# A change to a kernel

A Trainium2 kernel in Tile. Each change is traced through the code before it is run; then its result is given, and at the end why.

## The inputs

From the reference program:

~~~python
D_MODEL = 1024
BATCH = 1
SEQ = 256
DEPTH = 2
CTX_LEN = 256
GRID_W = 64
HEAD_DIM = 64
ROPE_BASE = 10000.0
BLOCK = 128
A_HEADS = 8
A_KV = 2
WINDOW = 128
B_HEADS = 8
B_KV = 2
LRU_WIDTH = D_MODEL
LRU_BLOCKS = 16
LRU_BLOCK_DIM = LRU_WIDTH // LRU_BLOCKS
CONV_W = 4
LRU_C = 8.0
D_FF = 4 * D_MODEL
N_BRANCH = 3
ALPHA = (2 * DEPTH) ** 0.25
BETA = (8 * DEPTH) ** -0.25
LN_EPS = 1e-5
RMS_EPS = 1e-6
NEG_INF = -1e30
IN_COLS = (A_HEADS + 2 * A_KV + B_HEADS + 2 * B_KV) * HEAD_DIM + 2 * LRU_WIDTH + N_BRANCH * D_MODEL
kernel_name = "hybrid_parallel_gated_dit_block"
_drawn_inputs = setup_inputs
def setup_inputs(seed: int = 0) -> dict:
    key = jax.random.key(seed)
    ks = jax.random.split(key, 32)
    f32 = jnp.float32
    L = DEPTH
    bd = LRU_BLOCK_DIM
    def nrm(k, shape, scale):
        return jax.random.normal(k, shape, f32) * scale
    u = jax.random.uniform(ks[17], (L, 2, LRU_WIDTH), f32, 0.9, 0.999)
    p = u ** (1.0 / LRU_C)
    c_lam = jnp.log(p) - jnp.log1p(-p)
    return {
        "x": nrm(ks[0], (BATCH, SEQ, D_MODEL), 1.0),
        "c": nrm(ks[1], (BATCH, D_MODEL), 1.0),
        "ctx": nrm(ks[2], (BATCH, CTX_LEN, D_MODEL), 1.0),
        "c_ctx": nrm(ks[3], (D_MODEL,), 1.0),
        "w_ada": nrm(ks[4], (L, D_MODEL, 6 * D_MODEL), D_MODEL ** -0.5),
        "b_ada": nrm(ks[5], (L, 6 * D_MODEL), 0.02),
        "w_in": nrm(ks[6], (L, D_MODEL, IN_COLS), D_MODEL ** -0.5),
        "a_sink": nrm(ks[7], (L, A_HEADS), 0.5),
        "b_q_gain": 1.0 + nrm(ks[8], (L, HEAD_DIM), 0.02),
        "b_k_gain": 1.0 + nrm(ks[9], (L, HEAD_DIM), 0.02),
        "c_conv_w": nrm(ks[10], (L, CONV_W, LRU_WIDTH), CONV_W ** -0.5),
        "c_conv_b": nrm(ks[11], (L, LRU_WIDTH), 0.02),
        "c_wr": nrm(ks[12], (L, 2, LRU_BLOCKS, bd, bd), bd ** -0.5),
        "c_br": nrm(ks[13], (L, 2, LRU_WIDTH), 0.02),
        "c_wi": nrm(ks[14], (L, 2, LRU_BLOCKS, bd, bd), bd ** -0.5),
        "c_bi": nrm(ks[15], (L, 2, LRU_WIDTH), 0.02),
        "c_lam": c_lam,
        "w_br_a": nrm(ks[18], (L, A_HEADS * HEAD_DIM, D_MODEL), BETA * (A_HEADS * HEAD_DIM) ** -0.5),
        "w_br_b": nrm(ks[19], (L, B_HEADS * HEAD_DIM, D_MODEL), BETA * (B_HEADS * HEAD_DIM) ** -0.5),
        "w_br_c": nrm(ks[20], (L, LRU_WIDTH, D_MODEL), BETA * LRU_WIDTH ** -0.5),
        "w_out": nrm(ks[21], (L, D_MODEL, D_MODEL), BETA * D_MODEL ** -0.5),
        "ln1_g": 1.0 + nrm(ks[22], (L, D_MODEL), 0.02),
        "ln1_b": nrm(ks[23], (L, D_MODEL), 0.02),
        "w_ff1": nrm(ks[24], (L, D_MODEL, D_FF), D_MODEL ** -0.5),
        "w_ff2": nrm(ks[25], (L, D_FF, D_MODEL), BETA * D_FF ** -0.5),
        "ln2_g": 1.0 + nrm(ks[26], (L, D_MODEL), 0.02),
        "ln2_b": nrm(ks[27], (L, D_MODEL), 0.02),
    }
def setup_inputs(seed=0):
    import zlib
    import numpy as np
    out = dict(_drawn_inputs(seed))
    spreads = {}
    factors = {'a_sink': 179.496,
     'b_q_gain': 30.032,
     'b_k_gain': 29.766,
     'c_conv_b': 3.864,
     'c_br': 51.4,
     'c_bi': 25.645}
    for name, (base, spread) in spreads.items():
        noise = np.random.default_rng([zlib.crc32(name.encode()), seed]).standard_normal(out[name].shape)
        drawn = base * np.exp(spread * noise) if base else spread * noise
        out[name] = __import__('jax').numpy.asarray(drawn.astype(out[name].dtype))
    for name, factor in factors.items():
        out[name] = (out[name] * factor).astype(out[name].dtype)
    return out
~~~

## The kernel

This version passes the check below. Parts that the changes do not touch are left out, as marked.

~~~python
from collections import deque
from contextlib import ExitStack
import concourse.bass as bass
import concourse.tile as tile
from concourse import mybir
from concourse._compat import with_exitstack
F32 = mybir.dt.float32
F32R = mybir.dt.float32r
AF = mybir.ActivationFunctionType
ALU = mybir.AluOpType
AX = mybir.AxisListType
D = 1024
KD = D // 128
SEQ = 256
T = 2 * SEQ
DEPTH = 2
HD = 64
FF = 4 * D
ALPHA = (2 * DEPTH) ** 0.25
LN_EPS = 1e-5
RMS_EPS = 1e-6
CTX, LAT = slice(0, SEQ), slice(SEQ, T)
BOTH = slice(0, T)
COL = dict(qA=0, kvA=512, qB=768, kvB=1280, xr=1536, yr=2560, g=3584)
VEC = {}
def _vec_layout():
    groups = [[("b_ada", 96)],
# ... lines 28 to 30 left out
    for gi, grp in enumerate(groups):
        r = 0
        for n, k in grp:
            VEC[n] = (gi, r, k, gi * 128 + r)
            r += k
    return groups
_VEC_GROUPS = _vec_layout()
class Kern:
    def __init__(self, tc, es, a):
        self.tc, self.nc, self.a = tc, tc.nc, a
        ec = es.enter_context
        self.pc = ec(tc.tile_pool(name="const", bufs=1))
        self.pl = ec(tc.tile_pool(name="layer", bufs=2))
# ... lines 44 to 49 stand in the diff
        self.pe = 0.0
        self.flags = set()
        self.bg = deque()
        self.bg_next = 0.0
        self.hi_act = True
    def g(self, name, dt=F32, shape=(128, T)):
        return self.pg.tile(list(shape), dt, tag="g", name=name)
    def ps(self, name):
        return self.pp.tile([128, 512], F32, tag="ps", name=name)
    def sm(self, name, n):
        return self.psm.tile([128, n], F32, tag="sm", name=name)
    def mm(self, out, lhsT, rhs, start, stop, cost=None, **kw):
        n = rhs.free_size()
        self.pe += cost if cost is not None else max(n * 0.42, 107)
        self.nc.tensor.matmul(out, lhsT, rhs, start=start, stop=stop, **kw)
    def tp(self, out, in_):
        if in_.dtype != F32:
            in_ = in_.bitcast(F32)
        self.pe += 107
        self.nc.tensor.transpose(out, in_, self.ident)
    def copy(self, eng, out, in_):
        if eng == "a":
            self.nc.scalar.copy(out, in_)
        elif eng == "v":
            self.nc.vector.tensor_copy(out, in_)
        else:
            self.nc.gpsimd.tensor_copy(out, in_)
    def split(self, hi, lo, src, eng="a"):
        self.copy(eng, hi, src)
        self.nc.vector.tensor_tensor(lo, src, hi.bitcast(F32), op=ALU.subtract)
# ... lines 80 to 82 left out
    def vr(self, name, i, n):
        c = VEC[name][3] + i
        return self.vt[:, c:c + n]
    def plan_units(self):
        a, U = self.a, []
        def cols(w, c0, r0=0, k=KD):
            return w[r0:r0 + 128 * k, c0:c0 + 256].rearrange("(k p) c -> p k c", p=128)
        for l in range(DEPTH):
            win = a["w_in"][l]
            order = [("xr", 0), ("xr", 1), ("yr", 0), ("yr", 1)] if l else [("xr", 0), ("yr", 0), ("xr", 1), ("yr", 1)]
            for n, b in order + [("xr", 2), ("yr", 2), ("xr", 3), ("yr", 3)]:
                U.append(((l, n, b), cols(win, COL[n] + 256 * b), KD))
            for n in ("kvA", "kvB"):
                U.append(((l, n), cols(win, COL[n]), KD))
            for n, gr in (("qA", 0), ("qA", 1), ("qB", 0), ("qB", 1)):
                U.append(((l, n, gr), cols(win, COL[n] + 256 * gr), KD))
            for j, br in enumerate("abc"):
# ... lines 100 to 105 stand in the diff
            f1 = lambda q: [((l, "f1", q, n), cols(a["w_ff1"][l], 1024 * q + 256 * n), KD) for n in range(4)]
            f2 = lambda q: [((l, "f2", q, n), cols(a["w_ff2"][l], 256 * n, 1024 * q), KD) for n in range(4)]
            U += f1(0) + f1(1) + f2(0) + f1(2) + f2(1) + f1(3) + f2(2) + f2(3)
        self.units = U
        self.u_dma = self.u_split = 0
        self.u_cur = -1
        self.raw, self.wt = {}, {}
        self.pieces = deque()
    def emit_dma(self, upto):
        while self.u_dma <= min(upto, len(self.units) - 1):
            i = self.u_dma
            _, src, k = self.units[i]
            raw = self.pr.tile([128, KD, 256], F32, tag="raw", name="raw")
            self.nc.sync.dma_start(out=raw[:, 0:k, :], in_=src)
            self.raw[i] = raw
            self.u_dma += 1
    def queue_split(self, i):
        if i >= len(self.units) or i < self.u_split:
            return
        assert i == self.u_split
        self.u_split += 1
        k = self.units[i][2]
        whi = self.pw.tile([128, KD, 256], F32R, tag="w", name="whi")
        wlo = self.pw.tile([128, KD, 256], F32R, tag="w", name="wlo")
        self.wt[i] = (whi, wlo)
        raw = self.raw.pop(i)
        for p in range(0, k, 2):
            def piece(p=p):
                self.split(whi[:, p:p + 2, :], wlo[:, p:p + 2, :], raw[:, p:p + 2, :],
                           "a" if self.hi_act else "v")
            self.pieces.append(piece)
    def flush_pieces(self):
        while self.pieces:
            self.pieces.popleft()()
    def take(self, key, prefetch=True):
# ... lines 141 to 153 stand in the diff
        self.ada_step()
        self.emit_dma(i + 2)
        self.queue_split(i + 1)
        self.emit_dma(i + 3 if not self.ada_q else i + 2)
        self.n_tick = 0
    def tick(self):
        self.n_tick += 1
        if self.pieces and self.n_tick % 3 == 1:
            self.pieces.popleft()()
        if self.bg and self.pe >= self.bg_next:
            self.bg_step()
    def bg_step(self):
        cost, f = self.bg.popleft()
        f()
        self.bg_next = self.pe + cost
# ... lines 169 to 199 stand in the diff
        pt = self.ps("ps_adaT")
# ... lines 201 to 247 stand in the diff
                    for s, src in ((0, a["c_ctx"]), (1, a["c"].rearrange("o d -> (o d)"))):
                        nc.scalar.dma_start(out=t[r + 8 * s:r + 8 * s + 8, :], in_=src.rearrange("(k p) -> k p", p=128))
                else:
                    src = a[n]
                    names = " ".join("abc"[:len(src.shape) - 1])
                    nc.scalar.dma_start(out=t[r:r + k, :],
                                        in_=src.rearrange(f"{names} (k p) -> ({names} k) p", p=128))
            vrow.append(t)
# ... lines 256 to 262 stand in the diff
            p = self.ps("ps_vec")
            nc.tensor.transpose(p[:, 0:n], t[0:n, :], self.ident[0:n, 0:n])
            nc.vector.tensor_copy(self.vt[:, 128 * gi:128 * gi + n], p[:, 0:n])
            if gi == 2:
                self.silu = pc.tile([128, KD, 32], F32, name="silu")
                nc.vector.memset(self.silu, 0.0)
                cc = self.vr("cc", 0, 16)
                sg = self.sm("sg", 16)
                nc.scalar.activation(sg, cc, AF.Sigmoid)
                nc.vector.tensor_tensor(self.silu[:, :, 0:2].rearrange("p k s -> p s k"),
                                        cc.rearrange("p (s k) -> p s k", s=2),
                                        sg.rearrange("p (s k) -> p s k", s=2), op=ALU.mult)
        self.x = []
        for k in range(KD):
            p = self.ps("ps_x")
            for t in range(4):
                self.tp(p[:, 128 * t:128 * t + 128], xin[t // 2][:, t % 2, 128 * k:128 * k + 128])
            xt = self.g("xT")
            self.copy("av"[k % 2], xt, p)
            self.x.append(xt)
        self.ones = pc.tile([128, 32], F32, name="ones")
        nc.vector.memset(self.ones, 1.0)
        self.comb = pc.tile([128, 128], F32, name="comb")
        nc.vector.memset(self.comb, 1.0 / (32 * D))
        self.eps_ln = pc.tile([128, 1], F32, name="eps_ln")
        nc.vector.memset(self.eps_ln, LN_EPS / ALPHA ** 2)
        self.eps_rms = pc.tile([128, 1], F32, name="eps_rms")
        nc.vector.memset(self.eps_rms, RMS_EPS)
        self.rc = pc.tile([128, 2, HD], F32, name="rc")
        self.rs = pc.tile([128, 2, HD], F32, name="rs")
        nc.scalar.dma_start(out=self.rc, in_=a["k_cos"])
        nc.scalar.dma_start(out=self.rs, in_=a["k_sin"])
        self.mask = pc.tile([128, 2, 128], F32, name="mask")
        nc.scalar.dma_start(out=self.mask, in_=a["k_mask"])
        self.gw = [[pc.tile([128, 4, 128], F32R, name=f"gw{i}{x}") for x in range(2)] for i in range(2)]
        zero = self.g("zero")
        nc.vector.memset(zero, 0.0)
        for t2 in self.gw:
            for t in t2:
                nc.gpsimd.tensor_copy(t, zero.rearrange("p (a b) -> p a b", a=4))
        lam = self.vr("c_lam", 0, 32)
# ... lines 304 to 308 left out
        self.sp = pc.tile([128, 32], F32, name="sp8")
        self.spn = pc.tile([128, 32], F32, name="sp8n")
        vv = nc.vector
        vv.tensor_scalar(ab, lam, -1.0, None, op0=ALU.mult)
        vv.tensor_tensor(ab, ab, lam, op=ALU.max)
        nc.scalar.activation(e, ab, AF.Exp, scale=-1.0)
        vv.tensor_scalar(s, e, 2.0, None, op0=ALU.add)
        vv.reciprocal(s, s)
        vv.tensor_tensor(y, e, s, op=ALU.mult)
        vv.tensor_tensor(y2, y, y, op=ALU.mult)
        vv.memset(s, 1.0 / 19)
        for n in range(17, 0, -2):
            vv.tensor_tensor(s, s, y2, op=ALU.mult)
            vv.tensor_scalar(s, s, 1.0 / n, None, op0=ALU.add)
        vv.tensor_tensor(s, s, y, op=ALU.mult)
        vv.tensor_scalar(ab, lam, -1.0, 0.0, op0=ALU.mult, op1=ALU.max)
        vv.scalar_tensor_tensor(s, s, 2.0, ab, op0=ALU.mult, op1=ALU.add)
        vv.tensor_scalar(self.sp, s, 8.0, None, op0=ALU.mult)
        vv.tensor_scalar(self.spn, s, -8.0, None, op0=ALU.mult)
        self.xd = self.pd.tile([KD, 128, T], F32, name="xd")
        self.ycd = self.pd.tile([KD, 128, T], F32, name="ycd")
    def layer_consts(self, l):
        nc, a = self.nc, self.a
        self.sink = self.pl.tile([128, 8], F32, tag="sink", name="sink")
        nc.sync.dma_start(out=self.sink, in_=a["a_sink"][l].partition_broadcast(128))
        self.nsink = self.pl.tile([128, 8], F32, tag="nsink", name="nsink")
        nc.vector.tensor_scalar(self.nsink, self.sink, -1.0, None, op0=ALU.mult)
        self.tab = {}
        for n in "qk":
            gt = self.pl.tile([128, HD], F32, tag="gain" + n, name="gain" + n)
            nc.sync.dma_start(out=gt, in_=a[f"b_{n}_gain"][l].partition_broadcast(128))
            tc_ = self.pl.tile([128, 2, HD], F32, tag="tabc" + n, name="tabc" + n)
            ts_ = self.pl.tile([128, 2, HD], F32, tag="tabs" + n, name="tabs" + n)
            gp = gt.rearrange("p (h r i) -> p h r i", h=2, r=2)
            for t in range(2):
                nc.gpsimd.tensor_tensor(tc_[:, t, :], self.rc[:, t, :], gt, op=ALU.mult)
                sv = self.rs[:, t, :].rearrange("p (h r i) -> p h r i", h=2, r=2)
                ov = ts_[:, t, :].rearrange("p (h r i) -> p h r i", h=2, r=2)
                for r in range(2):
                    nc.gpsimd.tensor_tensor(ov[:, :, r, :], sv[:, :, r, :], gp[:, :, 1 - r, :], op=ALU.mult)
            self.tab[n] = (tc_, ts_, gt)
    def cm(self, w, xs, cols, b, k=KD, name="ps_cm"):
        whi, wlo = w
        n = cols.stop - cols.start
        p = self.ps(name)
        o = p[:, 0:n]
        bs = slice(128 * b, 128 * b + 128)
        for i in range(k):
            xhi, xlo = xs[i]
            self.mm(o, whi[:, i, bs], xhi[:, cols], i == 0, False)
            self.mm(o, whi[:, i, bs], xlo[:, cols], False, False)
            self.mm(o, wlo[:, i, bs], xhi[:, cols], False, i == k - 1)
            self.tick()
            yield
        self.out = o
    def cm_now(self, *args, **kw):
# ... lines 365 to 386 stand in the diff
                                    in_=self.a[n][l, d, 2 * c:2 * c + 2].rearrange("b k e -> (b k) e"))
        hi, lo = self.gw[c % 2]
        for b in range(2):
            s = slice(64 * b, 64 * b + 64)
            nc.gpsimd.tensor_copy(hi[s, :, s], raw[s])
            nc.gpsimd.tensor_tensor(lo[s, :, s], raw[s], hi[s, :, s].bitcast(F32), op=ALU.subtract)
        return hi, lo
    def conv(self, l, c, p, cols):
# ... lines 395 to 399 left out
        r3 = p.rearrange("p (s t) -> p s t", t=SEQ)
        x3 = xc.rearrange("p (s t) -> p s t", t=SEQ)
        nc.scalar.activation(xc, p, AF.Identity, scale=w(1), bias=self.v("c_conv_b", 8 * l + c))
        for j, d in ((0, -1), (2, 1), (3, 2)):
            lo_, n = max(0, -d), SEQ - abs(d)
            o = x3[:, :, lo_:lo_ + n]
            nc.vector.scalar_tensor_tensor(o, r3[:, :, lo_ + d:lo_ + d + n], w(j), o, op0=ALU.mult, op1=ALU.add)
        self.split(hi, lo, xc, "v")
    def gates(self, l, c):
        nc = self.nc
        whi, wlo = self.lw.pop(c)
        xc, hi, lo = self.xc[c]
        for d in range(2):
            ps = []
            for j in range(2):
                p = self.ps("ps_gate")
                i = 2 * d + j
                self.mm(p, whi[:, i, :], hi, True, False)
                self.mm(p, whi[:, i, :], lo, False, False)
                self.mm(p, wlo[:, i, :], hi, False, True)
                ps.append(p)
            r, ig = self.g("lru_r"), self.g("lru_i")
            n = 16 * l + 8 * d + c
            nc.scalar.activation(r, ps[0], AF.Sigmoid, bias=self.v("c_br", n))
            nc.scalar.activation(ig, ps[1], AF.Sigmoid, bias=self.v("c_bi", n))
            self.lr[c, d] = (r, ig)
    LRU_PACE = 700
    def lru_rest(self, l, batch, cols):
        nc, bg = self.nc, self.bg
        st = {}
        cd = [(c, d) for c in batch for d in range(2)]
        n = lambda c, d: 16 * l + 8 * d + c
        for k in cd:
            def f(k=k):
                r, ig = self.lr.pop(k)
                th = self.g("lru_th")
                j = n(*k)
                nc.scalar.activation(th, r, AF.Tanh, scale=self.sp[:, j:j + 1])
                nc.gpsimd.tensor_tensor(ig, ig, self.xc[k[0]][0], op=ALU.mult)
                st[k] = [r, ig, th]
            bg.append((self.LRU_PACE, f))
        for k in cd:
            def f(k=k):
                r, ig, th = st[k]
                j = n(*k)
                nc.scalar.activation(r, r, AF.Exp, scale=self.spn[:, j:j + 1])
                q = self.g("lru_q")
                nc.gpsimd.tensor_tensor(q, r, r, op=ALU.mult)
                st[k].append(q)
            bg.append((self.LRU_PACE, f))
        for k in cd:
            def f(k=k):
                r, ig, th, q = st[k]
                nc.vector.scalar_tensor_tensor(q, q, 1.0, th, op0=ALU.add, op1=ALU.mult)
            bg.append((self.LRU_PACE, f))
        for k in cd:
            def f(k=k):
                r, ig, th, q = st[k]
                nc.scalar.activation(q, q, AF.Sqrt)
                nc.vector.tensor_tensor(ig, ig, q, op=ALU.mult)
            bg.append((self.LRU_PACE, f))
        for c in batch:
# ... lines 462 to 471 left out
            def f(c=c):
                hf, hb = st.pop((c, 0))[3], st.pop((c, 1))[3]
# ... lines 474 to 483 left out
        cols = BOTH if l == 0 else LAT
# ... lines 485 to 569 left out
        for st in zip(*lists):
# ... lines 571 to 581 left out
    def kstack(self, l, br, tb, x):
        nc = self.nc
        ks = self.g("kstk", F32R, (128, 2, 2, 2, HD))
# ... lines 585 to 589 left out
        self.ks[br, tb] = ks
        if all((br, t) in self.ks for t in range(4)):
# ... lines 592 to 600 left out
    def heads(self, l, br, tbs, nh, x_of, tabs, stack):
        xs, lists = {}, []
# ... lines 603 to 641 left out
        br, gr, tb = u
# ... lines 643 to 649 left out
    def s_step(self, u, j0, st):
        nc = self.nc
        br, gr, tb = u
        lat = tb >= 2
        nk, nb = (T, 2) if lat else (SEQ, 1)
        qt = self.qt[u]
        banks = [self.ps("ps_s") for _ in range(nb)]
        sc = [banks[0][:, 0:nk], banks[1][:, 0:nk] if lat else banks[0][:, nk:2 * nk]]
# ... lines 658 to 670 left out
        h0 = 4 * gr + j0
# ... lines 672 to 675 left out
        ps = []
# ... lines 677 to 698 left out
    def pv_step(self, u, kc, st, last):
        br, gr, tb = u
        if kc == 0:
            st["o"] = self.ps("ps_pv")
        t = st["pt"].pop(kc)
        for j in range(2):
            self.mm(st["o"][64 * j:64 * j + 64, 0:256], self.vv[br][:, kc, 64 * gr:64 * gr + 64], t[:, j::2, :],
                    kc == 0, last, cost=228)
        if last:
            for i in range(2):
                self.nc.vector.tensor_copy(self.y[br][2 * gr + i][:, 128 * tb:128 * tb + 128],
                                           st["o"][:, 128 * i:128 * i + 128])
    LAG_Q, LAG_S, LAG_T, PACE_S, PACE_T, DEPTH_U = 1600, 5500, 1300, 3000, 700, 3
    def attention(self, l):
        todo = deque((br, gr, tb) for br in "AB" for gr in range(2) for tb in ((2, 3, 0, 1) if l == 0 else (2, 3)))
# ... lines 714 to 716 left out
        while todo or live:
            now, soonest, step = self.pe, None, None
            for un in live:
                u, st = un["u"], un["st"]
                opts = []
                if un["pv"] < un["t"]:
                    opts.append((un["t_at"][un["pv"]] + self.LAG_T, "pv"))
                if un["s"] == 2 and un["t"] < un["n"]:
                    opts.append((max(un["s_at"] + self.LAG_S, t_next), "t"))
                if un["s"] < 2:
                    opts.append((max(un["q_at"] + self.LAG_Q, s_next), "s"))
                for at, what in opts:
                    if at <= now:
                        step = (un, what)
# ... lines 731 to 734 left out
            if step is None and todo and len(live) < self.DEPTH_U:
                u = todo[0]
                br, gr, tb = u
                if (l, "k", br) in self.flags and (l, "q") + u in self.flags:
# ... lines 739 to 742 left out
                    todo.popleft()
                    self.q_stage(u)
                    live.append(dict(u=u, st=dict(p=[], pt={}, kt=self.kt), s=0, t=0, pv=0, n=4 if tb >= 2 else 2,
                                     t_at=[], q_at=self.pe))
                    yield
                    continue
                if not live:
                    yield "need"
                    continue
            if step is None:
                if self.idle_filler:
                    self.pe = soonest
                else:
                    yield "wait"
                continue
            un, what = step
            u, st = un["u"], un["st"]
            if what == "pv":
                last = un["pv"] == un["n"] - 1
                self.pv_step(u, un["pv"], st, last)
                un["pv"] += 1
                if last:
                    live.remove(un)
                    left[u[0]] -= 1
                    if left[u[0]] == 0:
                        self.flags.add((l, "y", u[0]))
            elif what == "t":
                self.t_step(u, un["t"], st)
                un["t"] += 1
                un["t_at"].append(self.pe)
                t_next = self.pe + self.PACE_T
            else:
                self.s_step(u, 2 * un["s"], st)
                un["s"] += 1
                un["s_at"] = self.pe
                s_next = self.pe + (self.PACE_S if u[2] >= 2 else self.PACE_S / 2)
# ... lines 779 to 784 stand in the diff
        k = KD if br == "c" else KD // 2
        if br == "c":
            src = []
            for c in range(KD):
                t = self.g("yc")
                nc.sync.dma_start(out=t[:, cols], in_=self.ycd[c][:, cols])
                src.append(t)
        else:
            while (l, "y", br.upper()) not in self.flags:
                yield "need"
            src = self.y.pop(br.upper())
        ys = []
        for i in range(k):
            hi, lo = self.g("y_hi", F32R), self.g("y_lo", F32R)
# ... lines 799 to 823 stand in the diff
                    self.m[i] = (hi, lo)
    def residual(self, l, which, i, p, cols, x=None):
        nc = self.nc
# ... lines 827 to 833 stand in the diff
        for k in range(KD):
            j = k % 4
            self.mm(p[32 * j:32 * j + 32, 0:SEQ], self.ones, src[k], k < 4, k >= 4, cost=117, tile_position=(0, 32 * j))
        part = self.g(name)
        self.nc.scalar.copy(part[:, 0:SEQ], p[:, 0:SEQ])
        q = self.ps("ps_mean")
        self.mm(q[:, 0:SEQ], self.comb, part[:, 0:SEQ], True, True, cost=430)
        return q[:, 0:SEQ]
    def layernorm(self, l, which, s, final=False):
        nc = self.nc
        c = (CTX, LAT)[s]
        xs = [self.x[k][:, c] for k in range(KD)]
        mu = self.mean_rows(xs, "lnpart")
        sq = []
        for k in range(KD):
            nc.vector.tensor_tensor(xs[k], xs[k], mu, op=ALU.subtract)
            t = self.g("lnsq")
            nc.scalar.activation(t[:, 0:SEQ], xs[k], AF.Square)
            sq.append(t[:, 0:SEQ])
        var = self.mean_rows(sq, "lnpart")
        rstd = self.g("rstd")[:, 0:SEQ]
        nc.scalar.activation(rstd, var, AF.Sqrt, bias=self.eps_ln)
        nc.vector.reciprocal(rstd, rstd)
# ... lines 857 to 865 stand in the diff
                                    op0=ALU.mult, op1=ALU.add)
    def new_h(self):
        self.hn = [(self.g("h_hi", F32R), self.g("h_lo", F32R)) for _ in range(KD)]
    def tail_units(self, l, name, which, keys, xs, nxt=True):
        if l:
            for key in keys:
                w = self.take(key)
                for b in range(2):
                    p = self.cm_now(w, xs, LAT, b)
                    self.residual(l, which, 2 * key[-1] + b, p, LAT)
# ... lines 876 to 878 left out
        ws = [self.take(keys[0]), self.take(keys[1], prefetch=False)]
        for key, w in zip(keys, ws):
            for b in range(2):
                p = self.cm_now(w, xs, CTX, b)
                self.residual(l, which, 2 * key[-1] + b, p, CTX)
        self.new_h()
        self.layernorm(l, which, 0)
        for j, (key, w) in enumerate(zip(keys, ws)):
            if j:
                self.prefetch()
            for b in range(2):
                p = self.cm_now(w, xs, LAT, b)
                self.residual(l, which, 2 * key[-1] + b, p, LAT)
        self.h = self.hn
    def wout(self, l):
        cols = BOTH if l == 0 else LAT
        self.x = []
        for k in range(KD):
            t = self.g("xT")
            self.nc.sync.dma_start(out=t[:, cols], in_=self.xd[k][:, cols])
            self.x.append(t)
        for n in range(2):
            w = self.take((l, "wo", n))
# ... lines 902 to 905 left out
    def m_hl(self):
        return [self.m[i] for i in range(KD)]
# ... lines 908 to 914 left out
    def mlp(self, l):
        cols = BOTH if l == 0 else LAT
        f = {}
        def f1(q, ns=range(4)):
            for n in ns:
                w = self.take((l, "f1", q, n))
                for b in range(2):
# ... lines 922 to 924 left out
                    f.setdefault(q, []).append(t)
        def f2(q, ns=range(4)):
            for n in ns:
                w = self.take((l, "f2", q, n))
                for b in range(2):
                    self.residual(l, 2, 2 * n + b, self.cm_now(w, f[q], cols, b), cols)
        if l == 0:
            ws = [self.take((l, "f1", 0, 0)), self.take((l, "f1", 0, 1), prefetch=False)]
            f[0] = [(self.g("f_hi", F32R), self.g("f_lo", F32R)) for _ in range(4)]
            for c in (CTX, LAT):
                for j in range(2):
                    if c is LAT and j:
# ... lines 937 to 946 left out
        f.pop(0)
        f1(2)
        f2(1)
        f.pop(1)
        f1(3)
        f2(2)
        f.pop(2)
# ... lines 954 to 958 left out
    def pair(self, main, filler, ratio):
# ... lines 960 to 966 left out
        while True:
            if self.idle_filler or (tm * ratio <= tf and not hold):
# ... lines 969 to 972 left out
                if r is None:
                    continue
                if r == "need" and self.bg and self.idle_filler:
                    self.bg_step()
                    continue
# ... lines 978 to 985 left out
                self.idle_filler = True
            elif r == "need":
                r, d = run(main)
                if r == "end":
                    return
                if r == "need":
                    self.bg_step()
                elif r == "wait":
# ... lines 994 to 1005 stand in the diff
        for _ in self.kv(l, "A"):
            pass
        for _ in self.kv(l, "B"):
            pass
        for _ in self.q(l, "A", 0):
            pass
        def filler():
# ... lines 1013 to 1021 stand in the diff
            pass
        self.h = None
# ... lines 1024 to 1030 stand in the diff
@with_exitstack
def hybrid_block_kernel(es: ExitStack, tc: tile.TileContext, a: dict, out: bass.AP):
    nc = tc.nc
    K = Kern(tc, es, a)
    dbg = a.get("dbg", {})
    def dump(name, tiles):
        if name in dbg:
# ... lines 1038 to 1067 stand in the diff
_OUTS = [((1, SEQ, D), 'float32')]
def _constants():
    import numpy as np
    inv = np.float32(10000.0) ** (-np.arange(16, dtype=np.float32) / np.float32(16))
    t = np.arange(SEQ)
    cos = np.zeros((SEQ, HD), np.float32)
    sin = np.zeros((SEQ, HD), np.float32)
    for h, pos in ((0, t // 64), (1, t % 64)):
        ang = pos.astype(np.float32)[:, None] * inv[None, :].astype(np.float32)
# ... lines 1077 to 1086 left out
def kernel(**inputs):
# ... lines 1088 to 1090 left out
    from concourse import mybir as _mybir
    from concourse.bass_utils import run_bass_kernel_spmd as _run
    nc = _bacc.Bacc("TRN2", target_bir_lowering=False, num_devices=1)
    arrays, args = {}, {}
    data = {n: _np.ascontiguousarray(inputs[n]) for n in _INS}
    data.update(_constants())
    for name, v in data.items():
        arrays[f"in_{name}_dram"] = v
        args[name] = nc.dram_tensor(f"in_{name}_dram", v.shape, _mybir.dt.from_np(v.dtype), kind="ExternalInput").ap()
    (shape, dtype), = _OUTS
    out = nc.dram_tensor("out_0_dram", shape, _mybir.dt.from_np(_np.dtype(dtype)), kind="ExternalOutput").ap()
# ... lines 1102 to 1105 left out
~~~

## The check

Each version is built for the chip and then run in the instruction-level simulator with its race detector on. The run must end, and the outputs must be finite and agree with the reference within bounds. A version can fail by a data race, a semaphore race, a deadlock, NaN or inf, wrong values, a read of memory that it has not written, or a refusal by the build. The simulator fills memory that was never written with NaN and refuses most reads of bytes that still belong to an earlier tile. Tile gives a tile its slot at its first write; tiles of one tag take their slots in the order in which the code first writes them, while other ready work may be reordered; a deadlock over slots is found when the kernel is built. The race detector takes semaphore waits and drains, with what follows from them, as order. Queue order serves between TensorE's matmuls and transposes, except in the row-tile case below; on another engine it does not order a compute instruction's write after an earlier compute instruction's read, whatever the distance. It also counts as data races, when nothing orders them, two engines on one PSUM bank and 32-partition quadrant, reads included; two matmuls from different row tiles of one tiling mode into one bank and quadrant; and two Pool instructions in which different Q7 cores both read or both write the same 16 partitions, the cores being counted from each operand's start partition. A wait on an engine's compute instruction covers its earlier compute instructions. Most reads of SBUF or PSUM bytes last written under another tensor's name are refused, padding included.

## Change 1, to the kernel above

~~~diff
--- before.py
+++ after.py
@@ -44,6 +44,7 @@
         self.pg = ec(tc.tile_pool(name="gen", bufs=a.get("NG", 63)))
         self.pw = ec(tc.tile_pool(name="w", bufs=4))
         self.pr = ec(tc.tile_pool(name="raw", bufs=3))
+        self.pgw = ec(tc.tile_pool(name="gwraw", bufs=2))
         self.psm = ec(tc.tile_pool(name="small", bufs=24))
         self.pp = ec(tc.tile_pool(name="psum", bufs=8, space=bass.MemoryType.PSUM))
         self.pd = ec(tc.tile_pool(name="dram", bufs=1, space=bass.MemoryType.DRAM))
@@ -100,6 +101,7 @@
                 k = KD if br == "c" else KD // 2
                 for n in range(4):
                     U.append(((l, "g", br, n), cols(win, COL["g"] + 1024 * j + 256 * n), KD))
+                for n in range(4):
                     U.append(((l, "br", br, n), cols(a["w_br_" + br][l], 256 * n, 0, k), k))
             for n in range(4):
                 U.append(((l, "wo", n), cols(a["w_out"][l], 256 * n), KD))
@@ -141,13 +143,14 @@
         self.flush_pieces()
         i = self.u_cur = self.u_cur + 1
         assert self.units[i][0] == key, (self.units[i][0], key)
-        if i not in self.wt:
+        if i >= self.u_split:
             self.emit_dma(i)
             self.queue_split(i)
             self.flush_pieces()
         w = self.wt.pop(i)
         if prefetch:
             self.prefetch()
+        self.n_tick = 0
         return w
     def prefetch(self):
         i = self.u_cur
@@ -169,31 +172,40 @@
     def drain_bg(self):
         while self.bg:
             self.bg.popleft()[1]()
-    def ada_queue(self, l, grp):
-        st = {}
-        def dma(k):
-            raw = self.pr.tile([128, 2048], F32, tag="raw", name="raw_ada")
-            self.nc.sync.dma_start(out=raw, in_=self.a["w_ada"][l, 128 * k:128 * k + 128, 2048 * grp:2048 * grp + 2048])
-            st[k] = raw
-        def mms(k):
-            if k == 0:
+    def ada_queue(self, l, blocks):
+        nb, st = len(blocks), {}
+        ks = 4 // nb
+        def dma(i):
+            raw = self.pr.tile([128, ks, nb, 512], F32, tag="raw", name="raw_ada")
+            src = self.a["w_ada"][l, 128 * ks * i:128 * ks * (i + 1), :].rearrange("(k p) c -> p k c", p=128)
+            if nb == 4:
+                self.nc.sync.dma_start(out=raw[:, 0].rearrange("p b c -> p (b c)"),
+                                       in_=src[:, 0, 512 * blocks[0]:512 * blocks[0] + 2048])
+            else:
+                for j, b in enumerate(blocks):
+                    self.nc.sync.dma_start(out=raw[:, :, j, :], in_=src[:, :, 512 * b:512 * b + 512])
+            st[i] = raw
+        def mms(i):
+            if i == 0:
                 st["ps"] = self.ps("ps_ada")
-            raw = st.pop(k)
-            for j in range(4):
-                self.mm(st["ps"][32 * j:32 * j + 32, :], self.silu[:, k, :], raw[:, 512 * j:512 * j + 512],
-                        k == 0, k == KD - 1, cost=234, tile_position=(0, 32 * j))
-            if k == KD - 1:
-                self.ada_finish(l, grp, st["ps"])
-        for k in range(KD):
-            self.ada_q.append((lambda k=k: dma(k), lambda k=k: mms(k)))
+            raw = st.pop(i)
+            for k in range(ks):
+                kk = ks * i + k
+                for j in range(4):
+                    self.mm(st["ps"][32 * j:32 * j + 32, :], self.silu[:, kk, :], raw[:, k, j % nb, :],
+                            kk == 0, kk == KD - 1, tile_position=(0, 32 * j))
+            if ks * (i + 1) == KD:
+                self.ada_finish(l, blocks, st["ps"])
+        for i in range(KD // ks):
+            self.ada_q.append((lambda i=i: dma(i), lambda i=i: mms(i)))
     def ada_step(self):
         if self.ada_pend is not None:
             self.ada_pend()
             self.ada_pend = None
         if self.ada_q:
-            d, self.ada_pend = self.ada_q.popleft()
+            d, self.ada_pend = self.ada_q.pop(0)
             d()
-    def ada_finish(self, l, grp, ps):
+    def ada_finish(self, l, blocks, ps):
         nc = self.nc
         rows = self.g("ada_rows")
         nc.vector.tensor_copy(rows, ps)
@@ -201,47 +213,49 @@
         for i in range(4):
             self.tp(pt[:, 128 * i:128 * i + 128], rows[:, 128 * i:128 * i + 128])
         if l not in self.mod:
-            self.mod[l] = self.pl.tile([128, 48, 2], F32, tag="mod", name="mod")
-        m = self.mod[l][:, 16 * grp:16 * grp + 16, :]
+            self.mod[l] = {}
         src = pt.rearrange("p (i j r) -> p j i r", i=4, j=4)
-        for s in range(2):
-            nc.vector.tensor_tensor(
-                m[:, :, s].rearrange("p (j i) -> p j i", i=4), src[:, :, :, s],
-                self.vr("b_ada", 48 * l + 16 * grp, 16).rearrange("p (j i) -> p j i", i=4), op=ALU.add)
-        def mv(c):
-            return self.mod[l][:, 8 * c:8 * c + 8, :]
-        def new(name):
-            return self.pl.tile([128, KD, 2], F32, tag=name, name=name)
-        def ln_affine(which, lsrc, sc, sh):
-            gs, bs = new(f"gs{which}"), new(f"bs{which}")
+        for j, b in enumerate(blocks):
+            m = self.pl.tile([128, 4, 2], F32, tag=f"mod{b}", name=f"mod{b}")
             for s in range(2):
-                nc.vector.tensor_tensor(gs[:, :, s], self.vr(f"ln{which}_g", 8 * lsrc, 8), sc[:, :, s], op=ALU.mult)
-                nc.vector.tensor_tensor(bs[:, :, s], self.vr(f"ln{which}_b", 8 * lsrc, 8), sc[:, :, s], op=ALU.mult)
-            nc.vector.tensor_tensor(bs, bs, sh, op=ALU.add)
-            return gs, bs
-        if grp == 0:
-            sc = self.sc1 = new("sc1")
-            nc.vector.tensor_scalar(sc, mv(1), 1.0, None, op0=ALU.add)
-            if l > 0:
-                self.aff[l - 1, 2] = ln_affine(2, l - 1, sc, mv(0))
-        elif grp == 1:
-            g = self.gf[l, 1] = new("gf1")
-            nc.vector.tensor_scalar(g, mv(2), 0.5 / ALPHA, None, op0=ALU.mult)
-        else:
-            sc = new("sc2")
-            nc.vector.tensor_scalar(sc, mv(4), 1.0, None, op0=ALU.add)
-            self.aff[l, 1] = ln_affine(1, l, sc, mv(3))
-            g = self.gf[l, 2] = new("gf2")
-            nc.vector.tensor_scalar(g, mv(5), 1.0 / ALPHA, None, op0=ALU.mult)
+                nc.vector.tensor_tensor(m[:, :, s], src[:, j, :, s], self.vr("b_ada", 48 * l + 4 * b, 4), op=ALU.add)
+            self.mod[l][b] = m
+        def new(name, which, hf):
+            key = (name, l, which)
+            if key not in self.der:
+                self.der[key] = {}
+            t = self.pl.tile([128, 4, 2], F32, tag=f"{name}{which}{hf}", name=f"{name}{which}{hf}")
+            self.der[key][hf] = t
+            return t
+        for b in blocks:
+            what, hf = b // 2, b % 2
+            if what in (1, 4):
+                which = 0 if what == 1 else 1
+                sc, sh = self.mod[l][b], self.mod[l][b - 2]
+                g, bb = new("gs", which, hf), new("bs", which, hf)
+                nc.vector.tensor_scalar(g, sc, 1.0, None, op0=ALU.add)
+                if which == 0 and l == 0:
+                    nc.vector.tensor_copy(bb, sh)
+                    continue
+                ll, ln = (l - 1, 2) if which == 0 else (l, 1)
+                for s in range(2):
+                    nc.vector.tensor_tensor(bb[:, :, s], self.vr(f"ln{ln}_b", 8 * ll + 4 * hf, 4), g[:, :, s], op=ALU.mult)
+                    nc.vector.tensor_tensor(g[:, :, s], self.vr(f"ln{ln}_g", 8 * ll + 4 * hf, 4), g[:, :, s], op=ALU.mult)
+                nc.vector.tensor_tensor(bb, bb, sh, op=ALU.add)
+            elif what in (2, 5):
+                t = new("gf", 1 if what == 2 else 2, hf)
+                nc.vector.tensor_scalar(t, self.mod[l][b], (0.5 if what == 2 else 1.0) / ALPHA, None, op0=ALU.mult)
+    def dv(self, name, l, which, k, s):
+        return self.der[name, l, which][k // 4][:, k % 4, s:s + 1]
     def setup(self):
         nc, a, pc = self.nc, self.a, self.pc
-        self.ada_q, self.ada_pend = deque(), None
-        self.mod, self.aff, self.gf = {}, {}, {}
+        self.ada_q, self.ada_pend = [], None
+        self.mod, self.der = {}, {}
         self.ident = pc.tile([128, 128], F32, name="ident")
         nc.scalar.dma_start(out=self.ident, in_=a["k_ident"])
         vrow = []
         for gi, grp in enumerate(_VEC_GROUPS):
-            t = pc.tile([128, 128], F32, name=f"vrow{gi}")
+            t = self.g("vrow", shape=(128, 128))
             for n, k in grp:
                 r = VEC[n][1]
                 if n == "cc":
@@ -256,7 +270,6 @@
         xin = [self.pw.tile([128, 2, D], F32, tag="w", name="xin") for _ in range(2)]
         for s, src in ((0, a["ctx"]), (1, a["x"])):
             nc.scalar.dma_start(out=xin[s], in_=src[0].rearrange("(t p) d -> p t d", p=128))
-        self.ada_queue(0, 0)
         self.vt = pc.tile([128, 3 * 128], F32, name="vt")
         for gi, t in ((2, vrow[2]), (0, vrow[0]), (1, vrow[1])):
             n = sum(k for _, k in _VEC_GROUPS[gi])
@@ -365,22 +378,20 @@
         for _ in self.cm(*args, **kw):
             pass
         return self.out
-    def first_h(self):
-        nc = self.nc
-        self.h = []
-        for k in range(KD):
+    def first_h(self, ks):
+        nc = self.nc
+        for k in ks:
             h = self.g("hf")
             for s, c in ((0, CTX), (1, LAT)):
                 nc.scalar.activation(h[:, c], self.x[k][:, c], AF.Identity,
-                                     scale=self.sc1[:, k, s:s + 1], bias=self.mod[0][:, k, s:s + 1])
+                                     scale=self.dv("gs", 0, 0, k, s), bias=self.dv("bs", 0, 0, k, s))
             hi, lo = self.g("h_hi", F32R), self.g("h_lo", F32R)
             self.split(hi, lo, h, "v")
             self.h.append((hi, lo))
             nc.sync.dma_start(out=self.xd[k], in_=self.x[k])
-        self.x = None
     def lru_weights(self, l, c):
         nc = self.nc
-        raw = self.g("gw_raw", shape=(128, 4, 64))
+        raw = self.pgw.tile([128, 4, 64], F32, tag="gw", name="gw_raw")
         for d in range(2):
             for j, n in enumerate(("c_wr", "c_wi")):
                 nc.sync.dma_start(out=raw[:, 2 * d + j, :],
@@ -779,6 +790,16 @@
                 if un["s"] == 2:
                     self.qt.pop(u)
             yield
+    def merge_gates(self, l, br):
+        cols = BOTH if l == 0 else LAT
+        self.tg = []
+        for n in range(4):
+            w = self.take((l, "g", br, n))
+            for b in range(2):
+                yield from self.cm(w, self.h, cols, b)
+                t = self.g("tg")
+                self.nc.scalar.activation(t[:, cols], self.out, AF.Tanh, scale=0.5)
+                self.tg.append(t)
     def merge_branch(self, l, br, first, last):
         nc = self.nc
         cols = BOTH if l == 0 else LAT
@@ -799,25 +820,17 @@
             self.split(hi[:, cols], lo[:, cols], src[i][:, cols], "a")
             ys.append((hi, lo))
         for n in range(4):
-            tg = []
-            w = self.take((l, "g", br, n))
-            for b in range(2):
-                yield from self.cm(w, self.h, cols, b)
-                t = self.g("tg")
-                nc.scalar.activation(t[:, cols], self.out, AF.Tanh, scale=0.5)
-                tg.append(t)
             w = self.take((l, "br", br, n))
             for b in range(2):
                 yield from self.cm(w, ys, cols, b, k)
                 i = 2 * n + b
+                t = self.tg[i][:, cols]
+                nc.vector.scalar_tensor_tensor(t, t, 1.0, self.out, op0=ALU.add, op1=ALU.mult)
                 if first:
-                    m = self.g("m")
-                    nc.vector.scalar_tensor_tensor(m[:, cols], tg[b][:, cols], 1.0, self.out, op0=ALU.add, op1=ALU.mult)
-                    self.m[i] = m
+                    self.m[i] = self.tg[i]
                     continue
-                t, m = tg[b], self.m[i]
-                nc.vector.scalar_tensor_tensor(t[:, cols], t[:, cols], 1.0, self.out, op0=ALU.add, op1=ALU.mult)
-                nc.vector.tensor_tensor(m[:, cols], m[:, cols], t[:, cols], op=ALU.add)
+                m = self.m[i]
+                nc.vector.tensor_tensor(m[:, cols], m[:, cols], t, op=ALU.add)
                 if last:
                     hi, lo = self.g("m_hi", F32R), self.g("m_lo", F32R)
                     self.split(hi[:, cols], lo[:, cols], m[:, cols], "a")
@@ -827,7 +840,7 @@
         for s, c in ((0, CTX), (1, LAT)):
             if c.start >= cols.start and c.stop <= cols.stop:
                 o = p[:, c.start - cols.start:c.stop - cols.start]
-                nc.vector.scalar_tensor_tensor(self.x[i][:, c], o, self.gf[l, which][:, i, s:s + 1], self.x[i][:, c],
+                nc.vector.scalar_tensor_tensor(self.x[i][:, c], o, self.dv("gf", l, which, i, s), self.x[i][:, c],
                                                op0=ALU.mult, op1=ALU.add)
     def mean_rows(self, src, name):
         p = self.ps("ps_sum")
@@ -857,9 +870,9 @@
         for k in range(KD):
             nc.vector.tensor_tensor(xs[k], xs[k], rstd, op=ALU.mult)
             if not final:
-                gs, bs = self.aff[l, which]
+                nxt = (l, 1) if which == 1 else (l + 1, 0)
                 h = self.g("hf")[:, 0:SEQ]
-                nc.scalar.activation(h, xs[k], AF.Identity, scale=gs[:, k, s:s + 1], bias=bs[:, k, s:s + 1])
+                nc.scalar.activation(h, xs[k], AF.Identity, scale=self.dv("gs", *nxt, k, s), bias=self.dv("bs", *nxt, k, s))
                 hi, lo = self.hn[k]
                 self.split(hi[:, c], lo[:, c], h, "v")
             nc.gpsimd.tensor_scalar(xs[k], xs[k], self.v(f"ln{which}_g", 8 * l + k), self.v(f"ln{which}_b", 8 * l + k),
@@ -994,12 +1007,8 @@
                     self.pe += 200
     def layer(self, l):
         a = self.a
-        if l == 0:
-            for grp in (1, 2):
-                self.ada_queue(0, grp)
-        else:
-            for grp in (1, 2):
-                self.ada_queue(1, grp)
+        for g in ((4, 5, 6, 7), (8, 9, 10, 11)):
+            self.ada_queue(l, g)
         self.layer_consts(l)
         self.lru(l)
         self.ks, self.qs, self.qt, self.vv, self.y, self.m = {}, {}, {}, {}, {}, {}
@@ -1013,9 +1022,9 @@
             yield from self.q(l, "A", 1)
             yield from self.q(l, "B", 0)
             yield from self.q(l, "B", 1)
-            yield from self.merge_branch(l, "a", True, False)
-            yield from self.merge_branch(l, "b", False, False)
-            yield from self.merge_branch(l, "c", False, True)
+            for br in "abc":
+                yield from self.merge_gates(l, br)
+                yield from self.merge_branch(l, br, br == "a", br == "c")
         fl = filler()
         self.pair(self.attention(l), fl, a.get("RATIO", 1.2))
         for _ in fl:
@@ -1024,7 +1033,7 @@
         self.wout(l)
         if l == 0:
             self.layernorm(l, 1, 1)
-            self.ada_queue(1, 0)
+            self.ada_queue(1, (0, 1, 2, 3))
         else:
             self.layernorm(l, 1, 1)
         self.mlp(l)
@@ -1038,30 +1047,31 @@
             for i, t in enumerate(tiles):
                 nc.sync.dma_start(out=dbg[name][i], in_=t if t.dtype == F32 else t.bitcast(F32))
     K.dump = dump
-    if True:
-        K.plan_units()
-        K.setup()
+    K.plan_units()
+    K.setup()
+    K.h = []
+    for hf in range(2):
+        K.ada_queue(0, (hf, 2 + hf))
         while K.ada_q or K.ada_pend:
             K.ada_step()
-            K.emit_dma(0) if not K.ada_q else None
-        K.first_h()
-        dump("h0", [t[0] for t in K.h])
-        K.layer(0)
-        K.layernorm(0, 2, 1)
-        for k in range(KD):
-            nc.sync.dma_start(out=K.xd[k], in_=K.x[k])
-        dump("x1", K.x)
-        K.x = None
-        K.layer(1)
-        K.layernorm(1, 2, 1, final=True)
-        for t in range(2):
-            o = K.pw.tile([128, D], F32, tag="w", name="o")
-            for hf in range(2):
-                p = K.ps("ps_o")
-                for k in range(4):
-                    K.tp(p[:, 128 * k:128 * k + 128], K.x[4 * hf + k][:, SEQ + 128 * t:SEQ + 128 * t + 128])
-                K.copy("av"[hf], o[:, 512 * hf:512 * hf + 512], p)
-            nc.sync.dma_start(out=out[0, 128 * t:128 * t + 128, :], in_=o)
+        if hf == 0:
+            K.emit_dma(1)
+            for i in range(2):
+                K.queue_split(i)
+            K.flush_pieces()
+        K.first_h(range(4 * hf, 4 * hf + 4))
+    K.x = None
+    for l in range(DEPTH):
+        K.layer(l)
+    K.layernorm(1, 2, 1, final=True)
+    for t in range(2):
+        o = K.pw.tile([128, D], F32, tag="w", name="o")
+        for hf in range(2):
+            p = K.ps("ps_o")
+            for k in range(4):
+                K.tp(p[:, 128 * k:128 * k + 128], K.x[4 * hf + k][:, SEQ + 128 * t:SEQ + 128 * t + 128])
+            K.copy("av"[hf], o[:, 512 * hf:512 * hf + 512], p)
+        nc.sync.dma_start(out=out[0, 128 * t:128 * t + 128, :], in_=o)
 _INS = ['x', 'c', 'ctx', 'c_ctx', 'w_ada', 'b_ada', 'w_in', 'a_sink', 'b_q_gain', 'b_k_gain', 'c_conv_w', 'c_conv_b',
         'c_wr', 'c_br', 'c_wi', 'c_bi', 'c_lam', 'w_br_a', 'w_br_b', 'w_br_c', 'w_out', 'ln1_g', 'ln1_b',
         'w_ff1', 'w_ff2', 'ln2_g', 'ln2_b']
~~~

### Trace

**Step 1. Hunks in order.**
- Pools: new `gwraw` pool, 2 bufs.
- `plan_units`: four gate units, then four branch units per branch.
- `take`: tests `i >= self.u_split` and resets `n_tick`.
- `ada_queue`/`ada_finish`: 512-column blocks, `mod{b}` tiles, derived tiles in `self.der`, and `dv`.
- `setup`: `vrow` moves to tag `g`; `ada_queue(0, 0)` goes.
- `first_h(ks)`: done in halves.
- `lru_weights`: raw tile from `pgw`.
- `merge_gates` is added; `merge_branch` reads `self.tg` and accumulates in it.
- `residual`/`layernorm`: read `dv`.
- `layer`: new block lists and a gate loop.
- Driver: two ada halves, early splits, `for l in range(DEPTH): K.layer(l)`, with the lines between layers removed.

**Step 2. Space.** Per partition, from printed tiles:
- `gen` is 63 × 2048 = 129024. `w` is 4 × 8192 = 32768. `raw` is 3 × 8192 = 24576. `small` at the 32 columns the softplus tiles need is 24 × 128 = 3072.
- Const before is about 15808: ident 512, vt 1536, silu 1024, ones 128, comb 512, two eps padded to 64, rc and rs 1024, mask 1024, gw 8192, sp and spn 256, vrow 1536.
- Layer before is 2 × (2624 + 896) = 7040, so the old total is 212288.
- The change adds 2 × 1024 for `gwraw`, drops 1536 for `vrow`, and moves the modulation tiles from 896 to 24 × 32 = 768 per buffer, so −256. Net is +256, giving 212544.
- The Trainium skill's SBUF page gives about 208 KiB usable. The sum fits by about 300 bytes, as far as the printed tiles show; some tile lines are left out.

**Step 3. Ada blocks.** Does every derived tile get its sources?
- First call: `blocks` = (0, 2), `nb` = 2, `ks` = 2, four items. Item 0 covers kk 0, 1; item 3 covers kk 6, 7, and `ks * (i + 1) == KD` is 8 == 8, so `ada_finish` runs once.
- Row group j reads `raw[:, k, j % nb, :]`. Groups 2 and 3 repeat groups 0 and 1 and are ignored. The four groups are column tiles in different quadrants, each with its own `start`, so no zero region is shared.
- Block 0 gives what 0; block 2 gives what 1, hf 0, and `self.mod[l][b - 2]` is block 0, set in the loop just above. The second call gives blocks 1 and 3.
- For (8, 9, 10, 11), block 8 reads `mod[6]`, from the earlier (4, 5, 6, 7) call. For (1, (0, 1, 2, 3)), `ll, ln` = 0, 2, and bb is computed before g is overwritten. The names and indices hold.

**Step 4. Early splits.** Do units 0 and 1 fit the four `w` slots?
- `xin` holds two slots and is last read by the transposes in `setup`. Unit 0 takes the other two, and unit 1 takes the released pair.
- `take` for unit 0: `u_split` is 2, so the test is false and `self.wt.pop(0)` succeeds. `prefetch` calls `queue_split(1)`, which returns on `i < self.u_split`. At `take` of unit 1, `queue_split(2)` asks for slots freed by unit 0.
- `raw` has three slots; the ada items of half 0 are consumed before `emit_dma(1)`, and both raw units are split by `flush_pieces` before half 1 queues. This closes.

**Step 5. Merge order.** Units come as g0..g3, br0..br3; `merge_gates` takes the first four keys and `merge_branch` the rest, so the assertion in `take` holds. `t` is written in place and `self.m[i] = self.tg[i]` keeps it for branch a; the next `merge_gates` makes a fresh list. The operand mix is one PSUM input and one SBUF input, legal on VectorE. At branch c the printed tiles are 8 tg, 8 m, 16 ys, 16 m_hi/m_lo, with `h` finished at its gates: 48 of 63. During branch b, attention tiles also live in tag `g`, and several of those lines are left out; the total there cannot be formed.

**Step 6. Small moved tiles.** `gw_raw` in `gwraw` is filled by four DMAs before GpSimd reads it, on two slots. `vrow` under tag `g` is written by DMA in its rows and transposed only over `t[0:n, :]`, as laid out by `VEC`. Nothing is missed there.

**Step 7. The boundary between layers.** The old driver had, after `K.layer(0)`:
`K.layernorm(0, 2, 1)` and `nc.sync.dma_start(out=K.xd[k], in_=K.x[k])`.
The new driver is only `for l in range(DEPTH): K.layer(l)`. Does something else now do both?
- `layer` ends with `self.wout(l)`, `self.layernorm(l, 1, 1)`, `self.mlp(l)`. The calls there use which = 1, not 2. The hunk covers old lines 1024 to 1030, and line 1031 is the decorator, so no further call hides at the end of `layer`.
- The mlp and `tail_units` lines are unchanged. `tail_units` for l = 0 does `self.new_h()`, `self.layernorm(l, which, 0)` for s = 0, then the LAT residuals, then `self.h = self.hn`. The s = 1 half is left to the caller: after `wout` it is `self.layernorm(l, 1, 1)`, and after `mlp` it was the removed driver line. Lines 954 to 958 are left out but were the same when the driver supplied that call.

**Step 8. What layer 1 meets.** `new_h` at the end of layer 0's mlp makes 16 fresh tiles `h_hi`, `h_lo` of [128, 512]. `layernorm(0, 2, 0)` writes `hi[:, c]` and `lo[:, c]` with c = CTX, columns 0 to 255. Columns 256 to 511 are written by nobody. Layer 1 uses `cols = BOTH if l == 0 else LAT`, and `cm` passes `xhi[:, cols]` with LAT to the matmul, in the merge gates at the latest. The slots of tag `g` have held many earlier tiles by then, so these columns carry an earlier tile's bytes. That read is refused in simulation, on every schedule.

**Step 9. The second loss.** `wout(1)` reloads `self.xd[k][:, cols]`. The only remaining store to `xd` is in `first_h`, so layer 1 would add its residual onto the block's initial x. These bytes are written, so alone this would give wrong values; it comes later than step 8.

**Step 10. Weighing.** The slot pressure of step 5 is a possible build-time deadlock without evidence in the printed lines, and the space sum fits. The unwritten LAT half of `h` in layer 1 is certain and is met before the stale `xd`. The forecast is a refused read of memory not written under the `h_hi`/`h_lo` tiles.

Verdict before the run: it reads memory that it has not written, or goes out of bounds (chance of passing: 4 in 100).

### Result

The version read memory that it had not written, or went out of bounds.

~~~text
RuntimeError: Attempt to read data for sbuf tensor h_hi_8416 (id: 998) accessed memory that's potentially conflicting with
  - h_lo_5629 (line 57, id: 738)
~~~

## Trying a fix

Steps 7 and 8 found this fault. The refused `h_hi_8416` (id 998) is one of the tiles from `new_h` in the mlp tail; its unwritten LAT columns keep bytes of `h_lo_5629` (id 738), an earlier tile made at line 57. The removed driver lines must return, with the store of step 9.

~~~diff
--- before.py
+++ after.py
@@ -1064,4 +1064,9 @@
     for l in range(DEPTH):
         K.layer(l)
+        if l == 0:
+            K.layernorm(0, 2, 1)
+            for k in range(KD):
+                nc.sync.dma_start(out=K.xd[k], in_=K.x[k])
+            K.x = None
     K.layernorm(1, 2, 1, final=True)
     for t in range(2):
~~~

`layernorm(0, 2, 1)` fills columns 256 to 511 of all 16 `h` tiles, from the same layer 1 modulation tiles that its CTX call already used, and the store gives `wout(1)` the normalised x. The build had already succeeded without these lines; the restored norm adds `g` tiles, and the store makes the x tiles wait for it. A slot deadlock or a later fault hidden in layer 1 remains possible, but the old driver ran the same sequence, so a pass is likely. Chance of passing: 88 in 100.

The patched version passed the check.

The pass, in simulation and not on a chip, shows that the restored lines, taken together, supply what layer 1 lacked. No run tested the norm or the store alone, so the need for the store rests on the code. The mlp tail named in the cause rests on left-out lines; the pass agrees with it. The patch cures the fault and keeps the loop, giving up only its uniform body. The debug `dump("x1", K.x)` is not restored.

## Why change 1 failed

The deciding rule comes from the check: most reads of SBUF or PSUM bytes last written under another tensor's name are refused, as this one was. `tail_units` fills only the CTX half of the new `h` tiles and leaves the LAT half to its caller; before the change the driver's `K.layernorm(0, 2, 1)` supplied it.

By the code, a chip would be harmed too (not run): it would multiply stale bytes and add the residual to the wrong stream.

The trace in hindsight. Step 7 decided it, by asking what replaced the removed driver lines, and step 8 followed the unwritten half to the read. Steps 7 and 8 hold. The recounts agree: 212288 + 256 = 212544 bytes, within about 208 KiB; 48 tiles of 63 in step 5.

Steps 2, 5 and 8 rested partly on left-out lines (small tiles, attention tiles, the first layer 1 reader). The result settles the doubts of space and of a slot deadlock at build, since the program was built and ran, and the patched version passed with the same pools. The second fault of step 9 was not reached by the failing run; the patched version lacks it, because the store to `xd` is back.

To carry over. When separate per-layer driver calls are folded into a loop, check each removed statement between them for a half-tile write or DRAM store that the next layer reads, especially where a callee fills only one slice and leaves the other to its caller.
